# A change to a kernel

A Trainium2 kernel in Tile. Each change is traced through the code before it is run; then its result is given, and at the end why.

## The inputs

From the reference program:

~~~python
D_MODEL = 1024
BATCH = 1
SEQ = 256
DEPTH = 2
MEM_LEN = 256
EPS = 1e-6
D_FF = 2816
CONV_WIDTH = 3
CONV_CH = D_MODEL // 2
SWA_HEADS = 8
SWA_KV_HEADS = 2
SWA_HEAD_DIM = 64
WINDOW = 128
MOBA_HEADS = 8
MOBA_KV_HEADS = 4
MOBA_HEAD_DIM = D_MODEL // MOBA_HEADS
MOBA_BLOCK = 256
MOBA_TOPK = 3
MOBA_Q_CHUNK = 16
REL_BUCKETS = 32
REL_MAX_DIST = 128
REL_HEADS = SWA_HEADS
XA_HEADS = 4
XA_HEAD_DIM = 128
XA_W = XA_HEADS * XA_HEAD_DIM
N_EVEN = (DEPTH + 1) // 2
N_ODD = DEPTH // 2
SWA_Q_W = SWA_HEADS * SWA_HEAD_DIM
SWA_KV_W = SWA_KV_HEADS * SWA_HEAD_DIM
EVEN_IN = 3 * CONV_CH + SWA_Q_W + 2 * SWA_KV_W
EVEN_MIX = CONV_CH + SWA_Q_W
MOBA_Q_W = MOBA_HEADS * MOBA_HEAD_DIM
MOBA_KV_W = MOBA_KV_HEADS * MOBA_HEAD_DIM
ODD_IN = MOBA_Q_W + 2 * MOBA_KV_W
kernel_name = 'hybrid_shortconv_swa_moba_macaron'
_drawn_inputs = setup_inputs
def setup_inputs(seed: int = 0) -> dict:
    key = jax.random.key(seed)
    ks = jax.random.split(key, 32)
    f32 = jnp.float32
    def w(k, shape, fan_in):
        return jax.random.normal(k, shape, f32) * fan_in ** -0.5
    def gain(k, shape):
        return 1.0 + 0.02 * jax.random.normal(k, shape, f32)
    return {
        'x': jax.random.normal(ks[0], (BATCH, SEQ, D_MODEL), f32),
        'mem': jax.random.normal(ks[1], (BATCH, MEM_LEN, D_MODEL), f32),
        'ffn1_norm': gain(ks[2], (DEPTH, D_MODEL)),
        'ffn1_w_gate': w(ks[3], (DEPTH, D_MODEL, D_FF), D_MODEL),
        'ffn1_w_up': w(ks[4], (DEPTH, D_MODEL, D_FF), D_MODEL),
        'ffn1_w_down': w(ks[5], (DEPTH, D_FF, D_MODEL), D_FF),
        'mix_norm': gain(ks[6], (DEPTH, D_MODEL)),
        'ev_w_in': w(ks[7], (N_EVEN, D_MODEL, EVEN_IN), D_MODEL),
        'ev_conv_w': w(ks[8], (N_EVEN, CONV_WIDTH, CONV_CH), CONV_WIDTH),
        'ev_sinks': 0.5 * jax.random.normal(ks[9], (N_EVEN, SWA_HEADS), f32),
        'ev_w_out': w(ks[10], (N_EVEN, EVEN_MIX, D_MODEL), EVEN_MIX),
        'od_w_in': w(ks[11], (N_ODD, D_MODEL, ODD_IN), D_MODEL),
        'od_w_out': w(ks[12], (N_ODD, MOBA_Q_W, D_MODEL), MOBA_Q_W),
        'rel_bias': 0.2 * jax.random.normal(ks[13], (REL_BUCKETS, REL_HEADS), f32),
        'xa_norm': gain(ks[14], (DEPTH, D_MODEL)),
        'xa_w_q': w(ks[15], (DEPTH, D_MODEL, XA_W), D_MODEL),
        'xa_w_kv': w(ks[16], (DEPTH, D_MODEL, 2 * XA_W), D_MODEL),
        'xa_w_o': w(ks[17], (DEPTH, XA_W, D_MODEL), XA_W),
        'mem_norm': gain(ks[18], (D_MODEL,)),
        'ffn2_norm': gain(ks[19], (DEPTH, D_MODEL)),
        'ffn2_w_gate': w(ks[20], (DEPTH, D_MODEL, D_FF), D_MODEL),
        'ffn2_w_up': w(ks[21], (DEPTH, D_MODEL, D_FF), D_MODEL),
        'ffn2_w_down': w(ks[22], (DEPTH, D_FF, D_MODEL), D_FF),
        'final_norm': gain(ks[23], (D_MODEL,)),
    }
def setup_inputs(seed=0):
    import zlib
    import numpy as np
    out = dict(_drawn_inputs(seed))
    spreads = {}
    factors = {'ffn1_norm': 4.157,
     'ev_sinks': 5.402,
     'xa_norm': 8.0,
     'mem_norm': 8.0,
     'ffn2_norm': 6.158,
     'final_norm': 2.901}
    for name, (base, spread) in spreads.items():
        noise = np.random.default_rng([zlib.crc32(name.encode()), seed]).standard_normal(out[name].shape)
        drawn = base * np.exp(spread * noise) if base else spread * noise
        out[name] = __import__('jax').numpy.asarray(drawn.astype(out[name].dtype))
    for name, factor in factors.items():
        out[name] = (out[name] * factor).astype(out[name].dtype)
    return out
~~~

## The kernel

This version passes the check below. Parts that the changes do not touch are left out, as marked.

~~~python
import heapq
import math
from collections import deque
from contextlib import ExitStack
from itertools import chain
import numpy as np
import concourse.bacc as bacc
import concourse.bass as bass
import concourse.tile as tile
from concourse import mybir
from concourse.bass_utils import run_bass_kernel_spmd
from concourse.masks import make_identity
F32 = mybir.dt.float32
F32R = mybir.dt.float32r
AF = mybir.ActivationFunctionType
ALU = mybir.AluOpType
AX = mybir.AxisListType
PSUM = bass.MemoryType.PSUM
DRAM = bass.MemoryType.DRAM
P = 128
D = 1024
KT = D // P
S = 256
FF = 2816
FT = FF // P
DEPTH = 2
EPS = 1e-6
NEG = -1e30
BUCKETS = 32
MAX_DIST = 128
WINDOW = 128
WARM = 8
BLK = 8
CHUNK = 16
SIDE = 4
FIRST = KT * SIDE
STEP = S + SIDE * P
NTILES = 4 * (2 * KT * FT + FT * KT) + KT * 18 + KT * KT + KT * 16 + KT * KT + 2 * (KT * 12 + 4 * KT)
NORMS = ["ffn1_norm", "mix_norm", "xa_norm", "ffn2_norm"]
VCOL = {(n, l): (i * DEPTH + l) * KT for i, n in enumerate(NORMS) for l in range(DEPTH)}
# ... lines 41 to 43 left out
NVEC = VCOL["sinks"] + 8
class Stream:
    AHEAD_BLOCKS = 4
    AHEAD_CHUNKS = 3
    BUFS = 5
    def __init__(self, nc, pool, first, src):
        self.nc, self.pool, self.first, self.src = nc, pool, first, src
        self.order = []
        self.raw, self.split = {}, {}
        self.n_loaded = FIRST // BLK
        self.n_split = 0
        self.due = deque()
        self.n_due = 0
        self.fine = False
        self.part = None
        self.pin = None
    def _raw(self):
        return self.pool.tile([P, CHUNK * P], F32, name="raw", bufs=4)
    def load_first(self):
        rows = []
        for k in range(KT):
            if k % 2 == 0:
                t = self.raw[k // 2] = self._raw()
            o = k % 2 * STEP
            cuts = (0, S + P, STEP) if k == 0 else (0, STEP)
            for i, j in zip(cuts, cuts[1:]):
                (self.nc.scalar if k == 1 else self.nc.sync).dma_start(t[:, o + i:o + j], self.first[k][:, i:j])
            rows.append(t[:, o:o + S])
        return rows
    def chunk_of(self, b):
        if b * BLK < FIRST:
            return b, (S, STEP + S)
        c, o = divmod(b * BLK - FIRST, CHUNK)
        return FIRST // BLK + c, (o * P, (o + BLK // 2) * P)
    def _load_to(self, n):
        while self.n_loaded < min(n, FIRST // BLK + (NTILES - FIRST) // CHUNK):
            c = self.n_loaded
            t = self.raw[c] = self._raw()
            self.nc.sync.dma_start(t, self.src[c - FIRST // BLK])
            self.n_loaded += 1
    def _due_to(self, n):
        while self.n_due < min(n, NTILES // BLK):
            self.due.append(self.n_due)
            self.n_due += 1
    def begin(self):
        b = self.due.popleft()
        c, (left, right) = self.chunk_of(b)
        self._load_to(c + 1)
        hi = self.pool.tile([P, BLK * P], F32R, name="whi", bufs=self.BUFS)
        lo = self.pool.tile([P, BLK * P], F32R, name="wlo", bufs=self.BUFS)
        self.split[b] = (hi, lo)
        self.split.pop(b - self.BUFS, None)
        self.n_split = b + 1
        return hi, lo, self.raw[c], left, right
    def piece(self, block, i, j):
        hi, lo, raw, left, right = block
        o = left + i * P if i < BLK // 2 else right + (i - BLK // 2) * P
        src, at = raw[:, o:o + (j - i) * P], slice(i * P, j * P)
        for ins in (self.nc.scalar.activation(hi[:, at], src, AF.Copy),
                    self.nc.vector.tensor_tensor(lo[:, at], src, hi[:, at].bitcast(F32), op=ALU.subtract)):
            if self.pin:
                self.pin(ins)
    def step(self):
        if self.part:
            self.piece(self.part, BLK // 2, BLK)
            self.part = None
        elif self.due:
            self.part = self.begin()
            self.piece(self.part, 0, BLK // 2)
    def fill(self):
        if self.part:
            self.step()
        if not self.due:
            return
        block = self.begin()
        cuts = (0, BLK // 2, BLK) if self.fine else (0, BLK)
        for i, j in zip(cuts, cuts[1:]):
            self.piece(block, i, j)
    def flush(self):
        while self.due or self.part:
            self.fill()
    def take(self, name, layer, row, col, n=1, rows=1, other=None):
# ... lines 126 to 138 left out
        if self.part and self.n_split == b + 1 and o + n > BLK // 2:
            self.step()
        hi, lo = self.split[b]
        return hi[:, o * P:(o + n) * P], lo[:, o * P:(o + n) * P]
class Order:
    def __init__(self):
        self.t = 0.0
        self.tasks = []
        self.n = 0
    def after(self, delay, fn, cost):
        heapq.heappush(self.tasks, (self.t + delay, self.n, fn, cost))
        self.n += 1
# ... lines 151 to 167 left out
    def _task(self):
        _, _, fn, cost = heapq.heappop(self.tasks)
        self.t += cost
        fn()
def always():
    return 0.0
def paired(t):
    return t.rearrange("p (b a) -> p a b", b=2)
def halves(t):
    return t.rearrange("p (b a) -> p b a", b=2)
def unpaired(ps):
    return ps.rearrange("p (a b) -> p b a", b=2)
class Split:
    def __init__(self, t):
        v = t.rearrange("p (b m a) -> p b m a", b=2, m=2)
        self.v, self.hi, self.lo = v, v[:, :, 0], v[:, :, 1]
        self.both = paired(t)
        self.high, self.low = self.both[:, :P], self.both[:, P:]
def build(nc, tc, ctx, a):
    consts = ctx.enter_context(tc.tile_pool(name="consts", bufs=1))
    wpool = ctx.enter_context(tc.tile_pool(name="wpool", bufs=1))
    act = ctx.enter_context(tc.tile_pool(name="act", bufs=1))
    psum = ctx.enter_context(tc.tile_pool(name="psum", bufs=1, space=PSUM))
    dram = ctx.enter_context(tc.tile_pool(name="dram", bufs=1, space=DRAM))
    def acc_tile():
        return psum.tile([P, 512], F32, name="acc", bufs=4)
    def sc_tile():
        return psum.tile([P, 512], F32, name="sc", bufs=2)
    def tr_tile():
        return psum.tile([P, 512], F32, name="tr", bufs=2)
    def w1():
        return act.tile([P, S], F32, name="w1", bufs=8)
    def w2():
        return act.tile([P, 512], F32, name="w2", bufs=6)
    def p2():
        return act.tile([P, 512], F32R, name="p2", bufs=4)
    x = consts.tile([P, KT, S], F32, name="x")
    vecs = consts.tile([P, NVEC], F32, name="vecs")
    warm = consts.tile([P, P], F32, name="warm")
    nc.vector.memset(warm, 0.0)
    ws = Stream(nc, wpool, a["w0"], a["w"])
    nc.scalar.dma_start(vecs, a["vecs"])
    first_rows = ws.load_first()
    ws._load_to(ws.n_loaded + 1)
    ident = consts.tile([P, P], F32, name="ident")
    make_identity(nc, ident)
    ones = consts.tile([P, 1], F32, name="ones")
    nc.gpsimd.memset(ones, 1.0)
    mhalf = consts.tile([P, 2], F32, name="mhalf")
    nc.gpsimd.memset(mhalf, -0.5)
    nc.scalar.activation(act.tile([P, 2], F32, name="ms", bufs=2), warm[:, :2], AF.Silu)
    zeros = nc.const_aps.tensor_like(0.0, warm)
    pt = tr_tile()
    for _ in range(WARM):
        nc.tensor.matmul(pt[:, :P], zeros, zeros, start=True, stop=True)
    pe = Order()
    def col(key, k):
        c = VCOL[key] + k
        return vecs[:, c:c + 1]
    class Normed:
        pass
    def new_normed(key, name, n_bufs, keep=False):
        n = Normed()
        n.key = key
        n.x = [None] * KT
        n.name, n.n_bufs = name, n_bufs
        n.acc = None
        n.ready = False
        n.waiting = []
        n.keep = keep
        return n
    def normed_tile(n, k, src, stream=None):
        g = col(n.key, k)
        n.x[k] = x2 = Split(act.tile([P, 2 * S], F32R, name=n.name, bufs=n.n_bufs))
        nc.scalar.activation(x2.hi, halves(src), AF.Copy, scale=g)
        nc.vector.scalar_tensor_tensor(x2.lo, halves(src), g, x2.hi.bitcast(F32), op0=ALU.mult, op1=ALU.subtract)
        if stream is not None:
            squares(n, k, stream)
    def squares(n, k, stream):
        if k < KT - 2:
            if k % 2 == 0:
                return
            sq = w2()
            nc.scalar.activation(sq, stream[:, k - 1:k + 1].rearrange("p k s -> p (k s)"), AF.Square)
            if k == 1:
                n.acc = sq
            else:
                nc.vector.tensor_tensor(n.acc, n.acc, sq, op=ALU.add)
            if k == KT - 3:
                two, n.acc = n.acc, act.tile([P, S], F32, name="sqacc", bufs=2)
                nc.vector.tensor_tensor(n.acc, two[:, :S], two[:, S:], op=ALU.add)
        else:
            sq = act.tile([P, S], F32, name="sq", bufs=1)
            nc.scalar.activation(sq, stream[:, k], AF.Square)
            nc.vector.tensor_tensor(n.acc, n.acc, sq, op=ALU.add)
    def norm_scale(n, delay=2300, unpin=False, wide=True, turn=True):
        def sums():
            pt = tr_tile()
            ms = act.tile([P, 2], F32, name="ms", bufs=2)
            for t in range(2):
                part = n.acc[:, t * P:(t + 1) * P]
                if turn:
                    nc.tensor.transpose(pt[:, t * P:(t + 1) * P], part, ident)
                else:
                    nc.tensor.matmul(pt[:, t:t + 1], part, ones, start=True, stop=True)
            if turn:
                nc.vector.tensor_reduce(ms, halves(pt[:, :S]), axis=AX.X, op=ALU.add)
            nc.vector.tensor_scalar(ms, ms if turn else pt[:, :2], 1.0 / D, EPS, op0=ALU.mult, op1=ALU.add)
            n.rcol = act.tile([P, 2], F32, name="rcolm" if n.keep else "rcol", bufs=1 if n.keep else 2)
            nc.gpsimd.tensor_tensor(n.rcol, ms, mhalf, op=ALU.pow)
            pe.after(*((2200, spread, 120) if wide else (1400, known, 0)))
        def spread():
            pt = tr_tile()
            for t in range(2):
                nc.tensor.transpose(pt[:, t * P:(t + 1) * P], n.rcol[:, t:t + 1].to_broadcast([P, P]), ident)
            n.rbc = act.tile([P, S], F32, name="rbcm" if n.keep else "rbc", bufs=1 if n.keep else 2)
            nc.scalar.activation(n.rbc, pt[:, :S], AF.Copy)
            known()
        def known():
            n.ready = True
            ws.fine = False
            if unpin:
                ws.pin = None
            for fn in n.waiting:
                fn()
            n.waiting = []
        pe.after(delay, sums, 250)
    def when_scaled(n, fn):
        if n.ready:
            fn()
        else:
            n.waiting.append(fn)
    def mm(ps, w, x2, start, stop):
        nc.tensor.matmul(ps, w[0], x2.both, start=start, stop=False)
        nc.tensor.matmul(ps[:, :S], w[1], x2.high, start=False, stop=stop)
    def mm_narrow(ps, w, x2, start, stop):
        nc.tensor.matmul(ps[:, :S], w[0], x2.high, start=start, stop=False)
        nc.tensor.matmul(ps[:, :S], w[0], x2.low, start=False, stop=False)
        nc.tensor.matmul(ps[:, :S], w[1], x2.high, start=False, stop=stop)
    def join(out, ps):
        nc.scalar.activation(halves(out), unpaired(ps[:, S:]), AF.Copy)
        nc.vector.tensor_tensor(halves(out), unpaired(ps[:, :S]), halves(out), op=ALU.add)
        return out
    def copied(out, ps):
        nc.scalar.activation(halves(out), unpaired(ps[:, :S]), AF.Copy)
        return out
    def group(name, layer, c, n, evac, scaled=True):
        cell = []
        def part(ks):
            def go():
                if ks[0] == 0:
                    cell.append(acc_tile())
                ps = cell[0]
                for k in ks:
                    mm_narrow(ps, ws.take(name, layer, k * P, c), n.x[k], k == 0, k == KT - 1)
                if ks[-1] == KT - 1:
                    src = unpaired(ps[:, :S])
                    if not scaled:
                        evac(src)
                        return
                    if not n.ready:
                        src = halves(w1())
                        nc.scalar.activation(src, unpaired(ps[:, :S]), AF.Copy)
                    when_scaled(n, lambda: evac(src))
            return always, go, len(ks) * 327
        return [part(range(4)), part(range(4, 8))]
    def group_tok(name, layer, c, n, evac):
        ps = []
        def part(ks):
            def go():
                if ks[0] == 0:
                    ps.extend(acc_tile() for _ in range(2))
                for k in ks:
                    wh, wl = (paired(w) for w in ws.take(name, layer, k * P, c, 4))
                    for t in range(2):
                        xh, xl = (n.x[k].v[:, t, h] for h in range(2))
                        nc.tensor.matmul(ps[t], xh, wh, start=k == 0, stop=False)
                        nc.tensor.matmul(ps[t], xh, wl, start=False, stop=False)
                        nc.tensor.matmul(ps[t], xl, wh, start=False, stop=k == KT - 1)
                if ks[-1] == KT - 1:
                    when_scaled(n, lambda: evac(ps))
            return always, go, len(ks) * 1300
        return [part(range(k, k + 2)) for k in range(0, KT, 2)]
    def add_to_x(j, part, nxt):
        nc.vector.tensor_tensor(halves(x[:, j]), part, halves(x[:, j]), op=ALU.add)
        normed_tile(nxt, j, x[:, j], x)
    def split_into(x2, src):
        nc.scalar.activation(x2.hi, src, AF.Copy)
        nc.vector.tensor_tensor(x2.lo, src, x2.hi.bitcast(F32), op=ALU.subtract)
        return x2
    def h_tile():
        return Split(act.tile([P, 2 * S], F32R, name="h", bufs=FT))
    def split_tile(src):
        return split_into(h_tile(), src)
    def split_all(parts):
        for hi, _, src in parts:
            nc.scalar.activation(hi, src, AF.Copy)
        for hi, lo, src in parts:
            nc.vector.tensor_tensor(lo, src, hi.bitcast(F32), op=ALU.subtract)
    def to_tokens(out):
        tok = dram.tile([S, D], F32, name="tok")
        to = tok.rearrange("(c i) (k p j) -> p k i c j", i=32, p=4, j=32)
        for k in range(0, KT, 2):
            t = act.tile([P, 2 * S], F32, name="q2", bufs=2)
            tc.keep_in_program_order(nc.vector.transpose(t, x[:, k:k + 2].rearrange("p k s -> p (k s)")))
            for p in range(4):
                for i in range(2):
                    tc.keep_in_program_order(nc.gpsimd.dma_start(
                        to[p, k + i], t[32 * p:32 * p + 32, i * S:(i + 1) * S].rearrange("i (c j) -> i c j", j=32)))
        nc.gpsimd.dma_start(out, tok.rearrange("(u q) f -> q u f", u=2))
    def ffn(which, layer, n, nxt, first=False, last=False):
        h = [None] * FT
        gate, up = f"{which}_w_gate", f"{which}_w_up"
        def turned_back(f0, s, c):
            t = act.tile([P, 8 * c * 32], F32, name=("v", "k2")[f0 // 4 % 2], bufs=1)
            to = t.rearrange("p (b u c i) -> p u c b i", b=4, u=2, c=c)
            for u in range(2):
                nc.vector.transpose(to[:, u], s[u].rearrange("p (c b j) -> p c b j", c=c, b=4))
            d = dram.tile([P, 8 * c * 32], F32, name="turn", bufs=2)
            nc.gpsimd.dma_start(d, t)
            for b in range(4):
                nc.gpsimd.dma_start(t[32 * b:32 * b + 32].rearrange("j (a x) -> j a x", a=4),
                                   d.rearrange("(a j) (b x) -> b j a x", a=4, b=4)[b])
            back = t.rearrange("p (a u c i) -> p c u a i", a=4, u=2, c=c)
            def split():
                for i in range(c):
                    h[f0 + i] = x2 = h_tile()
                    hi, lo = (m.rearrange("p u (a i) -> p u a i", a=4) for m in (x2.hi, x2.lo))
                    tc.keep_in_program_order(nc.scalar.activation(hi, back[:, i], AF.Copy))
                    tc.keep_in_program_order(nc.vector.tensor_tensor(lo, back[:, i], hi.bitcast(F32), op=ALU.subtract))
            pe.after(22000, split, 0)
        def rows_of(name, c, bank, evac, other=None):
            ps = []
            def part(ks):
                def go():
                    if ks[0] == 0:
                        ps.extend(bank() for _ in range(2))
                    for k in ks:
                        wh, wl = (paired(w) for w in ws.take(name, layer, k * P, c, 4, other=other))
                        for u in range(2):
                            xh, xl = (n.x[k].v[:, u, m] for m in range(2))
                            nc.tensor.matmul(ps[u], xh, wh, start=k == 0, stop=False)
                            nc.tensor.matmul(ps[u], xh, wl, start=False, stop=False)
                            nc.tensor.matmul(ps[u], xl, wh, start=False, stop=k == KT - 1)
                    ws.flush()
                    if ks[-1] == KT - 1:
                        when_scaled(n, lambda: evac(ps))
                return always, go, len(ks) * 1300
            return [part(range(k, k + 2)) for k in range(0, KT, 2)]
        def hidden(f0):
            state = {}
            def r(u):
                return n.rcol[:, u:u + 1]
            def gated(ps):
                state["s"] = [w2() for _ in range(2)]
                for u in range(2):
                    nc.scalar.activation(state["s"][u], ps[u], AF.Silu, scale=r(u))
            def product(ps):
                for u, t in enumerate(state["s"]):
                    nc.vector.scalar_tensor_tensor(t, ps[u], r(u), t, op0=ALU.mult, op1=ALU.mult)
                turned_back(f0, state["s"], 4)
            def both(ps):
                ts = [w2()[:, :S] for _ in range(2)]
                for u, t in enumerate(ts):
                    g, v = ps[u].rearrange("p (a b) -> p b a", b=2)[:, 0], ps[u].rearrange("p (a b) -> p b a", b=2)[:, 1]
                    nc.scalar.activation(t, g, AF.Silu, scale=r(u))
                    nc.vector.scalar_tensor_tensor(t, v, r(u), t, op0=ALU.mult, op1=ALU.mult)
                turned_back(f0, ts, 2)
            if f0 + 4 > FT:
                return rows_of(gate, f0 * P, acc_tile, both, up)
            return (rows_of(gate, f0 * P, sc_tile if f0 // 4 % 2 else acc_tile, gated) +
                    rows_of(up, f0 * P, acc_tile, product))
        def have(ks):
            return lambda: math.inf if any(h[k] is None for k in ks) else 0.0
        def down(j, ks, cell):
            def go():
                if ks[0] == 0:
                    cell.append((sc_tile if j in (4, 5) else acc_tile)())
                ps = cell[0]
                ws.fine = j == KT - 1
                for k in ks:
                    w = ws.take(f"{which}_w_down", layer, k * P, j * P)
                    (mm_narrow if ws.fine else mm)(ps, w, h[k], k == 0, k == FT - 1)
                if ks[-1] == FT - 1:
                    for part in (ps[:, :S],) if ws.fine else (ps[:, :S], ps[:, S:]):
                        nc.vector.scalar_tensor_tensor(halves(x[:, j]), unpaired(part), 0.5, halves(x[:, j]),
                                                       op0=ALU.mult, op1=ALU.add)
                    normed_tile(nxt, j, x[:, j], x)
                ws.flush()
            return have(ks), go, len(ks) * 327
        def downs():
            cells = [[] for _ in range(KT)]
            cuts = (0, FT // 4 * 4 - 4, FT // 4 * 4, FT)
            return ([down(j, range(*cut), cells[j]) for cut in zip(cuts, cuts[1:]) for j in range(4)] +
                    [down(j, range(FT), cells[j]) for j in range(4, KT)])
        def down_tok():
            late = 2 * (ws.BUFS - 1)
            pss, got, mean = {}, {}, [EPS, EPS]
            def part(fs, *regions):
                c = regions[0][1] // 512
                def go():
                    for f in fs:
                        if (f, c) not in got:
                            got[f, c] = ws.take(f"{which}_w_down", layer, f * P, c * 512, 4)
                        for reg in regions:
                            u, c0, c1 = reg
                            if f == 0:
                                pss[reg] = (sc_tile if c == 1 and c1 - c0 == 512 else acc_tile)()[:, :c1 - c0]
                            ps = pss[reg]
                            wh, wl = (paired(w)[:, (c0 - c * 512) // 2:(c1 - c * 512) // 2] for w in got[f, c])
                            hh, hl = (h[f].v[:, u, m] for m in range(2))
                            nc.tensor.matmul(ps, hh, wh, start=f == 0, stop=False)
                            nc.tensor.matmul(ps, hh, wl, start=False, stop=False)
                            nc.tensor.matmul(ps, hl, wh, start=False, stop=f == FT - 1)
                    if fs[-1] == FT - 1:
                        for u, c0, c1 in regions:
                            evac_tok(u, slice(c0, c1), pss[u, c0, c1])
                return have(fs), go, sum(len(fs) * (c1 - c0) * 654 // 512 for _, c0, c1 in regions)
            def evac_tok(u, at, ps):
                y = xtok[:, u, at]
                nc.vector.scalar_tensor_tensor(y, ps, 0.5, y, op0=ALU.mult, op1=ALU.add)
                ms = act.tile([P, 1], F32, name="mean", bufs=4)
                junk = w2()[:, :at.stop - at.start]
                nc.vector.tensor_tensor_reduce(junk, y, y, 1.0 / D, mean[u], ALU.mult, ALU.add, ms)
                mean[u] = ms
                if at.stop < D:
                    nc.gpsimd.tensor_tensor(y, y, gfin[:, at], op=ALU.mult)
                    return
                r = act.tile([P, 1], F32, name="rcol", bufs=2)
                nc.gpsimd.tensor_tensor(r, ms, mhalf[:, 0:1], op=ALU.pow)
                nc.vector.tensor_tensor(y, y, gfin[:, at], op=ALU.mult)
                out = a["out"][u * P:(u + 1) * P]
                cuts = (0, 384, 704, D)
                nc.scalar.activation(xtok[:, u, :cuts[1]], xtok[:, u, :cuts[1]], AF.Copy, scale=r)
                nc.scalar.dma_start(out[:, :cuts[1]], xtok[:, u, :cuts[1]])
                for i, j in zip(cuts[1:], cuts[2:]):
                    nc.vector.tensor_scalar(xtok[:, u, i:j], xtok[:, u, i:j], r, None, op0=ALU.mult)
                    nc.sync.dma_start(out[:, i:j], xtok[:, u, i:j])
            end = range(FT - late, FT)
            right = ((0, 512, D), (1, 512, 768), (1, 768, D))
            return [part(range(i, i + 2), (0, 0, 512), (1, 0, 512)) for i in range(0, FT, 2)] + [
                part(range(FT - late), *right)] + [part(end, reg) for reg in right]
        if first:
            for k in range(KT):
                pe.after(12000 + 1800 * (k // 2), lambda k=k: squares(n, k, x), 0)
        norm_scale(n, 18900 if first else 2300, unpin=True, turn=not first, wide=False)
        if last:
            xtok = act.tile([P, 2, D], F32, name="bias", bufs=1)
            gfin = act.tile([P, D], F32, name="kT", bufs=1)
            src = a["final_norm"]
            nc.sync.dma_start(gfin, bass.AP(tensor=src.tensor, offset=src.offset, ap=[[0, P], [1, D]]))
            when_scaled(n, lambda: pe.after(6000, lambda: to_tokens(xtok), 0))
        ups = [f for f0 in range(0, FT, 4) for f in hidden(f0)]
        pe.run(ups + (down_tok() if last else downs()))
    def small(name):
        return act.tile([P, 2], F32, name=name, bufs=4)
    def normalize(pr, spans, den):
        inv = small("inv")
        nc.vector.reciprocal(inv, den)
        for t, (a0, a1) in enumerate(spans):
            nc.scalar.activation(pr[:, a0:a1], pr[:, a0:a1], AF.Copy, scale=inv[:, t:t + 1])
    CAUSAL = ((0, P), (P, 3 * P))
    FULL = ((0, S), (S, 2 * S))
    def softmax(pss, bias, sink):
        pr = w2()
        neg, den = small("neg"), small("den")
        for t, (a0, a1) in enumerate(CAUSAL):
            view = halves if len(pss[t].shape) == 3 else lambda v: v
            b = bias[:, :] if t else bias[:, P:]
            nc.vector.tensor_tensor_reduce(view(pr[:, a0:a1]), pss[t], view(b), -1.0,
                                           -NEG if sink is None else sink[1], ALU.add, ALU.min, neg[:, t:t + 1])
        for t, (a0, a1) in enumerate(CAUSAL):
            nc.scalar.activation(pr[:, a0:a1], pr[:, a0:a1], AF.Exp, bias=neg[:, t:t + 1], scale=-1.0,
                                 accum_out=den[:, t:t + 1])
        if sink is not None:
            es = small("es")
            nc.scalar.activation(es, neg, AF.Exp, bias=sink[0])
            ws.fill()
            nc.vector.tensor_tensor(den, den, es, op=ALU.add)
# ... lines 547 to 550 left out
    def q2_tile():
        return Split(act.tile([P, 2 * S], F32R, name="q2", bufs=2))
    def attend_all(n, q2, k2, v2, values, done):
        state = {}
        def go_scores():
            ps = state["ps"] = sc_tile()
            for t in range(2):
                out = ps[:, t * S:(t + 1) * S]
                qh, ql = (q2.v[:, t, m] for m in range(2))
                nc.tensor.matmul(out, qh, k2.high, start=True, stop=False)
                nc.tensor.matmul(out, qh, k2.low, start=False, stop=False)
                nc.tensor.matmul(out, ql, k2.high, start=False, stop=True)
            when_scaled(n, soft)
        def soft():
# ... lines 565 to 568 left out
            for t, (a0, a1) in enumerate(FULL):
                nc.scalar.activation(halves(pr[:, a0:a1]), unpaired(ps[:, a0:a1]), AF.Exp, bias=neg[:, t:t + 1],
                                     scale=n.rs[:, t:t + 1], accum_out=den[:, t:t + 1])
            ws.step()
# ... lines 573 to 581 left out
            state["p"] = pr
            pe.after(4300, go_turn, 450)
        def go_turn():
            if len(turned) > 1:
                pe.after(500, go_turn, 0)
                return
            turned.append(True)
# ... lines 589 to 597 left out
            state["pT"] = [m.rearrange("p (b u a) -> p u a b", b=2, u=2) for m in (hi, lo)]
            pe.after(2200, go_weigh, 680)
        def go_weigh():
            if values() > pe.t:
                pe.after(min(values() - pe.t, 1300), go_weigh, 0)
                return
            turned.pop()
# ... lines 605 to 612 left out
            ws.step()
        pe.after(1000, go_scores, 680)
    turned = []
    def weigh_two(prs, v2, store, delay):
        state = {}
        def go_turn():
            if turned:
                pe.after(400, go_turn, 0)
                return
            turned.append(True)
# ... lines 623 to 634 left out
            state["pT"] = (paired(hi), paired(lo)), (end.high, end.low)
            pe.after(1600, go_weigh, 1000)
        def go_weigh():
            turned.clear()
            out = tr_tile()
            for t, (ph, pl) in enumerate(state["pT"]):
                ps = out if t == 0 else out[:, S:]
                vh, vl = v2(t)
                nc.tensor.matmul(ps, vh, ph, start=t == 0, stop=False)
                nc.tensor.matmul(ps, vh, pl, start=False, stop=False)
                nc.tensor.matmul(ps, vl, ph, start=False, stop=t == 1)
            store(out.rearrange("p (q s) -> p s q", s=2))
            ws.flush()
        pe.after(delay, go_turn, 700)
    def attend_causal(q, k2, bias, prs):
        def go_scores():
            q2 = split_into(q2_tile(), halves(q))
            ps = sc_tile()
            for t, (out, kh, kl) in enumerate(((ps[:, :P], k2.hi[:, 0], k2.lo[:, 0]), (ps[:, P:3 * P], k2.high, k2.low))):
                qh, ql = (q2.v[:, t, m] for m in range(2))
                nc.tensor.matmul(out, qh, kh, start=True, stop=False)
                nc.tensor.matmul(out, qh, kl, start=False, stop=False)
                nc.tensor.matmul(out, ql, kh, start=False, stop=True)
            prs.append(softmax([ps[:, :P], unpaired(ps[:, P:3 * P])], bias, None))
        pe.after(1400, go_scores, 680)
    def attend_two(q, k2, v2, biases, sinks, done):
        state = {}
# ... lines 662 to 674 left out
        def store(out):
            x2 = h_tile()
            parts = [(slice(64 * s, 64 * s + 64), out[64 * s:64 * s + 64, s]) for s in range(2)]
            split_all([(x2.hi[r], x2.lo[r], halves(src)) for r, src in parts])
            done(x2)
        pe.after(1400, go_scores, 1000)
    def out_proj(name, layer, o, nxt, early):
        n_k = len(o)
        fillers = []
        for js, cuts in ((range(0, 4), (0, *early, n_k)), (range(4, 8), (0, n_k))):
            ps = {}
            for part, j in [(range(*cut), j) for cut in zip(cuts, cuts[1:]) for j in js]:
                def ready(part=part):
                    got = [o[k] for k in part]
                    return math.inf if any(g is None for g in got) else max(g[1] for g in got)
                def go(j=j, part=part, ps=ps):
                    if part[0] == 0:
                        ps[j] = acc_tile()
                    for k in part:
                        mm_narrow(ps[j], ws.take(name, layer, k * P, j * P), o[k][0], k == 0, k == n_k - 1)
                    if part[-1] == n_k - 1:
                        add_to_x(j, unpaired(ps[j][:, :S]), nxt)
                        ws.flush()
                fillers.append((ready, go, len(part) * 327))
        return fillers
    line = dram.tile([2, 8, 384], F32, name="line")
    dists = dram.tile([2, P, 8, 384], F32, name="dists")
    def make_bias(behind):
        t = act.tile([8, 768 + BUCKETS + 1], F32, name="kT", bufs=1)
        by, tab = t[:, :768], t[:, 768:]
        nc.gpsimd.tensor_copy(tab[:, :1], behind[:8, :1])
        nc.gpsimd.dma_start(tab, a["table"])
        w, near = 384, S - BUCKETS // 2
        for col, i, j in runs():
            if i < near:
                nc.gpsimd.tensor_copy(by[:, w + i:w + j], tab[:, col:col + 1].to_broadcast([8, j - i]))
        nc.gpsimd.tensor_copy(by[:, w + near:w + S], tab[:, BUCKETS // 2:BUCKETS])
        for i, j in ((0, S - WINDOW), (w + S, w + 384)):
            nc.gpsimd.tensor_copy(by[:, i:j], tab[:, BUCKETS:].to_broadcast([8, j - i]))
        nc.gpsimd.tensor_copy(by[:, S - WINDOW:w], by[:, w + S - WINDOW:])
        nc.gpsimd.dma_start(line.rearrange("w h i -> h w i"), by.rearrange("h (w i) -> h w i", w=2))
        for i in range(2):
            nc.gpsimd.dma_start(dists[i], bass.AP(tensor=line.tensor, offset=line.offset + i * 8 * 384,
                                                  ap=[[0, P], [1, 8 * 384]]).rearrange("p (h i) -> p h i", h=8))
    def load_bias(which):
        t = act.tile([P, 8, 256], F32, name="bias", bufs=1)
        nc.gpsimd.dma_start(t, bass.AP(tensor=dists.tensor, offset=dists.offset + which * P * 8 * 384 + 127,
                                       ap=[[8 * 384 - 1, P], [384, 8], [1, 256]]))
        return t
    made = {}
    def k_groups(name, layer, c, n, k2):
        def evac(h):
            def fn(t):
                k = w1()
                nc.vector.tensor_tensor(halves(k), t, halves(n.rbc), op=ALU.mult)
                split_into(k2[h], halves(k))
            return fn
        return [f for h in range(4) for f in group(name, layer, c + h * P, n, evac(h))]
    def v_group(name, layer, c, n, vh, vl):
        def evac(pss):
            for t, ps in enumerate(pss):
                r = n.rcol[:, t:t + 1]
                nc.scalar.activation(vh[:, t], ps, AF.Copy, scale=r)
                nc.vector.scalar_tensor_tensor(vl[:, t], ps, r, vh[:, t].bitcast(F32), op0=ALU.mult, op1=ALU.subtract)
        return group_tok(name, layer, c, n, evac)
    def mem_v_group(layer, half, vh, vl):
        at = slice(half * S, (half + 1) * S)
        ps = []
        def evac(t):
            r = mn.rcol[:, t:t + 1]
            nc.scalar.activation(vh[:, t, at], ps[t], AF.Copy, scale=r)
            nc.vector.scalar_tensor_tensor(vl[:, t, at], ps[t], r, vh[:, t, at].bitcast(F32), op0=ALU.mult, op1=ALU.subtract)
        def part(k0):
            def go():
                if k0 == 0:
                    ps.extend(acc_tile()[:, :S] for _ in range(2))
                w = [[paired(w) for w in ws.take("xa_w_kv", layer, k * P, 512 + half * S, 4, 2)] for k in (k0, k0 + 2)]
                for t in range(2):
                    for k in range(k0, k0 + 4):
                        xh, xl = (mn.x[k].v[:, t, m] for m in range(2))
                        wh, wl = (w[:, k % 2 * P:(k % 2 + 1) * P] for w in w[(k - k0) // 2])
                        nc.tensor.matmul(ps[t], xh, wh, start=k == 0, stop=False)
                        nc.tensor.matmul(ps[t], xh, wl, start=False, stop=False)
                        nc.tensor.matmul(ps[t], xl, wh, start=False, stop=k == KT - 1)
                    if k0 + 4 == KT:
                        evac(t)
                if k0 + 4 == KT:
                    made[layer, half] = pe.t + 1300
            return always, go, 8 * 3 * 112
        return [part(0), part(4)]
    def collector(o, i):
        def done(t):
            o[i] = (t, pe.t + 900)
        return done
    def kv2_tiles():
        k = act.tile([P, 4 * S], F32R, name="kT", bufs=1)
        for s in range(4):
            r = slice(64 * (1 - s % 2), 64 * (1 - s % 2) + 64)
            nc.gpsimd.memset(k[r, s * S:(s + 1) * S].bitcast(F32), 0.0)
        v = act.tile([P, 2 * S], F32R, name="v", bufs=1)
        return (k[:, :2 * S], k[:, 2 * S:]), (v[:, :S], v[:, S:])
    def even_mixer(n, nxt, bias, sinks, kv2, extra):
        k2, v2 = kv2
        o = [None] * 8
        def evac_k(t):
            kT = w1()
            nc.vector.tensor_tensor(halves(kT), t, halves(n.rbc), op=ALU.mult)
            for s in range(2):
                r, at = slice(64 * s, 64 * s + 64), slice(s * S, (s + 1) * S)
                nc.scalar.activation(k2[0][r, at], kT[r], AF.Copy)
                nc.vector.tensor_tensor(k2[1][r, at], kT[r], k2[0][r, at].bitcast(F32), op=ALU.subtract)
        def evac_v(t):
            vT = w1()
            nc.vector.tensor_tensor(halves(vT), t, halves(n.rbc), op=ALU.mult)
            def go():
                pt = tr_tile()
                for i in range(2):
                    nc.tensor.transpose(pt[:, i * P:(i + 1) * P], vT[:, i * P:(i + 1) * P], ident)
                nc.scalar.activation(v2[0], pt[:, :S], AF.Copy)
                nc.vector.tensor_tensor(v2[1], pt[:, :S], v2[0].bitcast(F32), op=ALU.subtract)
            pe.after(800, go, 150)
        def evac_q(i):
            def fn(t):
                q = w1()
                nc.vector.scalar_tensor_tensor(halves(q), t, 64 ** -0.5, halves(n.rbc), op0=ALU.mult, op1=ALU.mult)
                attend_two(q, k2, lambda t: [v[:, t * P:(t + 1) * P] for v in v2], [bias[:, i], bias[:, i + 4]],
                           [[t[:, h:h + 1] for t in sinks] for h in (i, i + 4)], collector(o, 4 + i))
            return fn
        conv = {}
        def evac_c(c):
            def fn(t):
                conv[c] = act.tile([P, S], F32, name="cg", bufs=1)
                nc.scalar.activation(halves(conv[c]), t, AF.Copy)
            return fn
        def square_scale():
            n.rsq = act.tile([P, S], F32, name="sq", bufs=1)
            nc.scalar.activation(n.rsq, n.rbc, AF.Square)
        def evac_u(c):
            def fn(t):
                u = w1()
                nc.vector.tensor_tensor(halves(u), t, halves(n.rsq), op=ALU.mult)
                cv = act.tile([P, S + 2], F32, name="cv", bufs=2)
                nc.gpsimd.memset(cv[:, :2], 0.0)
                nc.gpsimd.tensor_tensor(cv[:, 2:], u, conv[c], op=ALU.mult)
                conv[c] = cv
            return fn
        def evac_b(c):
            def fn(t):
                cv = conv[c]
                taps = [col("conv", j * 4 + c) for j in range(3)]
                b = w1()
                nc.vector.tensor_tensor(halves(b), t, halves(n.rbc), op=ALU.mult)
                y = w1()
                nc.scalar.activation(y, cv[:, :S], AF.Copy, scale=taps[0])
                nc.vector.scalar_tensor_tensor(y, cv[:, 1:S + 1], taps[1], y, op0=ALU.mult, op1=ALU.add)
                nc.vector.scalar_tensor_tensor(y, cv[:, 2:S + 2], taps[2], y, op0=ALU.mult, op1=ALU.add)
                nc.vector.tensor_tensor(y, y, b, op=ALU.mult)
                collector(o, c)(split_tile(halves(y)))
                ws.flush()
            return fn
        W = "ev_w_in"
        f = group(W, 0, 2048, n, evac_k) + group(W, 0, 2176, n, evac_v)
        for i in range(4):
            f += group(W, 0, 1536 + i * P, n, evac_q(i))
        for c in range(4):
            f += group(W, 0, 512 + c * P, n, evac_c(c), scaled=False) + group(W, 0, 1024 + c * P, n, evac_u(c))
            f += group(W, 0, c * P, n, evac_b(c))
        when_scaled(n, square_scale)
        norm_scale(n)
        pe.run(f + extra + out_proj("ev_w_out", 0, o, nxt, ()))
    def odd_mixer(n, nxt, bias, extra):
        k2 = [h_tile() for _ in range(4)]
        vh, vl = (act.tile([P, 2, 512], F32R, name=name, bufs=1) for name in ("kT", "v"))
        o = [None] * 8
        prs = [[] for _ in range(4)]
        def evac_q(h):
            c, s = divmod(h, 2)
            def store(out):
                tiles = [h_tile() for _ in range(2)]
                split_all([(t.hi, t.lo, halves(out[:, i])) for i, t in enumerate(tiles)])
                for i, t in enumerate(tiles):
                    collector(o, 2 * c + i)(t)
            def fn(t):
                q = w1()
                nc.vector.scalar_tensor_tensor(halves(q), t, 128 ** -0.5, halves(n.rbc), op0=ALU.mult, op1=ALU.mult)
                attend_causal(q, k2[c], bias[:, h], prs[c])
                if s == 1:
                    weigh_two(prs[c], lambda t: [v[:, t, c * P:(c + 1) * P] for v in (vh, vl)], store, 6600)
            return fn
        W = "od_w_in"
        f = k_groups(W, 0, 1024, n, k2) + v_group(W, 0, 1536, n, vh, vl)
        for h in range(8):
            f += group(W, 0, h * P, n, evac_q(h))
        norm_scale(n)
        pe.run(f + extra + out_proj("od_w_out", 0, o, nxt, (6,)))
    def memory(layer, n, nxt, k2):
        o = [None] * 4
        v2 = act.tile([P, 2, 2, 512], F32R, name="bias", bufs=1)
        def scale():
            n.rs = small("rs")
            nc.vector.tensor_scalar(n.rs, n.rcol, 128 ** -0.5, None, op0=ALU.mult)
        def evac_q(h):
            def fn(t):
                at = slice(h * P, (h + 1) * P)
                attend_all(n, split_into(q2_tile(), t), k2[h], lambda u: (v2[:, 0, u, at], v2[:, 1, u, at]),
                           lambda: made.get((layer, h // 2), math.inf), collector(o, h))
                ws.step()
            return fn
        when_scaled(n, scale)
        norm_scale(n, wide=False, turn=False)
        ws.pin = tc.keep_in_program_order
        f = [group("xa_w_q", layer, h * P, n, evac_q(h), scaled=False) for h in range(4)]
        v = [mem_v_group(layer, i, v2[:, 0], v2[:, 1]) for i in range(2)]
        pe.run(f[0] + f[1] + v[0] + f[2] + f[3] + v[1] + out_proj("xa_w_o", layer, o, nxt, (2, 3)))
    xn = lambda key: new_normed(key, "x", KT)
    n = xn(("ffn1_norm", 0))
    ws._due_to(ws.AHEAD_BLOCKS)
    for k in range(KT):
        normed_tile(n, k, first_rows[k])
        if k % 2 == 0:
            block = ws.begin()
        cuts = (0, 1, SIDE) if k == 0 else (0, SIDE)
        for i, j in zip(cuts, cuts[1:]):
            ws.piece(block, k % 2 * SIDE + i, k % 2 * SIDE + j)
        if k == KT // 2 - 1:
            nc.gpsimd.tensor_copy(x[:, 0, :1], block[1][:, :1].bitcast(F32))
            nc.sync.dma_start(x, a["xT"])
    ws._load_to(ws.n_loaded + 1)
    nxt = xn(("mix_norm", 0))
    early = {}
    nsinks = consts.tile([P, 8], F32, name="nsinks")
    def biases():
        nc.vector.tensor_scalar(nsinks, vecs[:, VCOL["sinks"]:VCOL["sinks"] + 8], -1.0, None, op0=ALU.mult)
        make_bias(n.rcol)
        early["bias"] = load_bias(0)
    mn = new_normed("mem_norm", "h", FT, keep=True)
    def load_mem():
        mem = wpool.tile([P, KT, S], F32, name="raw", bufs=4)
        nc.sync.dma_start(mem, a["memT"])
        return mem
    def mem_scale():
        mem = load_mem()
        for k in range(KT):
            squares(mn, k, mem)
        norm_scale(mn, 30000, turn=False)
    pe.after(30000, biases, 0)
    pe.after(60000, mem_scale, 0)
    ffn("ffn1", 0, n, nxt, first=True)
    bias, sinks = early["bias"], (vecs[:, VCOL["sinks"]:VCOL["sinks"] + 8], nsinks)
    def mem_keys(layer):
        k2 = act.tile([P, 4, 2 * S], F32R, name="k2", bufs=1)
        keys[layer] = [Split(k2[:, h]) for h in range(4)]
        pe.after(9000, lambda: [normed_tile(mn, k, m[:, k]) for m in [load_mem()] for k in range(KT)], 0)
        return k_groups("xa_w_kv", layer, 0, mn, keys[layer])
    keys = {}
    n, nxt = nxt, xn(("xa_norm", 0))
    even_mixer(n, nxt, bias, sinks, kv2_tiles(), mem_keys(0))
    n, nxt = nxt, xn(("ffn2_norm", 0))
    memory(0, n, nxt, keys[0])
    bias = load_bias(1)
    n, nxt = nxt, xn(("ffn1_norm", 1))
    ffn("ffn2", 0, n, nxt)
    n, nxt = nxt, xn(("mix_norm", 1))
    ffn("ffn1", 1, n, nxt)
    n, nxt = nxt, xn(("xa_norm", 1))
    odd_mixer(n, nxt, bias, mem_keys(1))
    n, nxt = nxt, xn(("ffn2_norm", 1))
    memory(1, n, nxt, keys[1])
    ffn("ffn2", 1, nxt, None, last=True)
    assert len(ws.order) == NTILES, (len(ws.order), NTILES)
    return ws.order
def runs():
    n = 255 - np.arange(S)
    exact = BUCKETS // 2
    nf = np.maximum(n, 1).astype(np.float32)
    large = exact + (np.log(nf / np.float32(exact)) / np.float32(math.log(MAX_DIST / exact))
                     * np.float32(BUCKETS - exact)).astype(np.int32)
    bucket = np.where(n < exact, n, np.minimum(large, BUCKETS - 1))
    cuts = [0] + [i for i in range(1, S) if bucket[i] != bucket[i - 1]] + [S]
    return [(BUCKETS - 1 - int(bucket[i]), i, j) for i, j in zip(cuts, cuts[1:])]
def tokens_last(m):
    return np.ascontiguousarray(m.reshape(S, KT, P).transpose(2, 1, 0))
def kernel(**inputs):
    inp = {k: np.asarray(v) for k, v in inputs.items()}
    nc = bacc.Bacc("TRN2", target_bir_lowering=False, num_devices=1)
    shapes = {"w0": (KT, P, STEP), "w": ((NTILES - FIRST) // CHUNK, P, CHUNK * P), "xT": (P, KT, S), "memT": (P, KT, S), "vecs": (P, NVEC), "final_norm": (1, D),
              "table": (8, BUCKETS + 1)}
    a = {k: nc.dram_tensor(f"in_{k}", s, F32, kind="ExternalInput").ap() for k, s in shapes.items()}
    a["out"] = nc.dram_tensor("out", (S, D), F32, kind="ExternalOutput").ap()
    with tile.TileContext(nc, schedule_with_timeline_sim=True) as tc, ExitStack() as ctx:
        order = build(nc, tc, ctx, a)
    heads = np.concatenate([np.r_[i * 64:i * 64 + 64, (i + 4) * 64:(i + 4) * 64 + 64] for i in range(4)])
    cols = np.r_[0:1536, 1536 + heads, 2048:2304]
    rows = np.r_[0:512, 512 + heads]
    w = {k: inp[k] for k in inp if "_w_" in k}
    w["ev_w_in"] = inp["ev_w_in"][:, :, cols]
    w["ev_w_out"] = inp["ev_w_out"][:, rows]
    xT = tokens_last(inp["x"][0])
    first = np.empty((KT, P, STEP), inp["x"].dtype)
    first[:, :, :S] = xT.transpose(1, 0, 2)
    stream = np.empty(((NTILES - FIRST) // CHUNK, P, CHUNK, P), inp["x"].dtype)
    for i, (name, layer, r, c, step) in enumerate(order):
        t = w[name][layer, r:r + P, c:c + P * step:step]
        if i < FIRST:
            o = S + i % SIDE * P
            first[i // SIDE, :, o:o + P] = t
        else:
            stream[(i - FIRST) // CHUNK, :, (i - FIRST) % CHUNK] = t
    vecs = [inp[n][l].reshape(KT, P) for n in NORMS for l in range(DEPTH)]
    vecs += [inp["mem_norm"].reshape(KT, P)]
    vecs += [inp["ev_conv_w"][0].reshape(12, P)]
    table = np.full((8, BUCKETS + 1), NEG, inp["x"].dtype)
    table[:, :BUCKETS] = inp["rel_bias"][::-1].T
    sinks = np.repeat(inp["ev_sinks"][:1], P, axis=0)
    arrays = {
        "w0": first,
        "w": stream.reshape(shapes["w"]),
        "xT": xT,
        "memT": tokens_last(inp["mem"][0]),
        "vecs": np.ascontiguousarray(np.concatenate([np.concatenate(vecs).T, sinks], axis=1)),
        "final_norm": inp["final_norm"].reshape(1, D),
        "table": table,
    }
    r = run_bass_kernel_spmd(nc, [{f"in_{k}": v for k, v in arrays.items()}], core_ids=[0])
    return r.results[0]["out"].reshape(1, S, D)
~~~

## The check

Each version is built for the chip and then run in the instruction-level simulator with its race detector on. The run must end, and the outputs must be finite and agree with the reference within bounds. A version can fail by a data race, a semaphore race, a deadlock, NaN or inf, wrong values, a read of memory that it has not written, or a refusal by the build. The simulator fills memory that was never written with NaN and refuses most reads of bytes that still belong to an earlier tile. Tile gives a tile its slot at its first write; tiles of one tag take their slots in the order in which the code first writes them, while other ready work may be reordered; a deadlock over slots is found when the kernel is built.

## Change 1, to the kernel above

~~~diff
--- before.py
+++ after.py
@@ -275,7 +275,7 @@
             nc.vector.tensor_scalar(ms, ms if turn else pt[:, :2], 1.0 / D, EPS, op0=ALU.mult, op1=ALU.add)
             n.rcol = act.tile([P, 2], F32, name="rcolm" if n.keep else "rcol", bufs=1 if n.keep else 2)
             nc.gpsimd.tensor_tensor(n.rcol, ms, mhalf, op=ALU.pow)
-            pe.after(*((2200, spread, 120) if wide else (1400, known, 0)))
+            pe.after(*((12000 if n.keep else 2200, spread, 120) if wide else (1400, known, 0)))
         def spread():
             pt = tr_tile()
             for t in range(2):
@@ -395,7 +395,7 @@
                     hi, lo = (m.rearrange("p u (a i) -> p u a i", a=4) for m in (x2.hi, x2.lo))
                     tc.keep_in_program_order(nc.scalar.activation(hi, back[:, i], AF.Copy))
                     tc.keep_in_program_order(nc.vector.tensor_tensor(lo, back[:, i], hi.bitcast(F32), op=ALU.subtract))
-            pe.after(22000, split, 0)
+            pe.after(34000 if f0 < FT // 4 * 4 - 4 else 22000, split, 0)
         def rows_of(name, c, bank, evac, other=None):
             ps = []
             def part(ks):
~~~

### Trace

1. Hunks, in order.
   - Hunk 1, `sums`: with `wide`, `spread` is queued 12000 after `sums` for a kept norm (only `mn`), and 2200 otherwise. It touches the `tr` PSUM tag, `rcolm`, `rbcm` and the `ready` flag of `mn`.
   - Hunk 2, `turned_back`: `split` is queued at 34000 if `f0 < FT // 4 * 4 - 4`, else 22000. FT = 22, so the bound is 16: f0 = 0, 4, 8, 12 get 34000, and 16 and 20 keep 22000. It touches tags `v`, `k2` (bufs=1), `h` (bufs=22) and the moment `h[f0 + i]` stops being None. No shape or index changes.

2. Hunk 1: can `mn.rbc` be read before `spread` writes it? `mem_scale` runs at 60000, `sums` near 90000 and `spread` now near 102000. The readers are the evacuations of `k_groups("xa_w_kv", ...)`, which pass through `when_scaled(n, ...)`. `known()` sets `n.ready` only after the activation writes `n.rbc`. `mem_v_group` reads `mn.rcol` without that guard, but `rcol` is written in `sums`, which did not move. `spread` takes its `tr_tile()` inside itself, so no bank is held for longer.

3. `known` of `mn` also sets `ws.fine = False`, now about 10000 later. Does it land in the last down column? That column starts after ups of 5 * 20800 + 10400 = 114400, so 102000 still lies inside the ups. Closed.

4. Hunk 2: when does each staging tag come round? `name=("v", "k2")[f0 // 4 % 2]` gives 0:v, 4:k2, 8:v, 12:k2, 16:v, 20:k2, one buffer each. A normal `hidden(f0)` is gate plus up, each four parts of `len(ks) * 1300` = 2600, so 20800. f0 = 20 meets `if f0 + 4 > FT`, which yields one `rows_of` only: 10400.

5. First trip, f0 = 0: `turned_back` at about 23650, once `known()` of the norm has run, `split` at about 57650, next `v` user (f0 = 8) at about 62650. The reads are emitted first. f0 = 4 to f0 = 12 is again 41600 > 34000. f0 = 8 to f0 = 16 is also 41600. These three close.

6. f0 = 12 to f0 = 20: let T be the moment of `turned_back(12)`. `turned_back(16)` comes at T + 20800 and `turned_back(20)` at T + 20800 + 10400 = T + 31200. The split of 12 is due at T + 34000. Before the change it was due at T + 22000, ahead of T + 31200. Queued tasks add in ffn1 of layer 0 only 250 for `sums` of `mn` and 120 for `spread`: T + 31570, still earlier. The body of `run` is left out. The printed up fillers return `always`, so nothing in them asks time to jump past 34000. The same spacing holds in all four FFNs.

7. What is emitted in that order? First `nc.vector.transpose(to[:, u], ...)` writes the new `k2` tile. Afterwards come the reads of the old one: the activation of `back[:, i]` and the subtraction `tensor_tensor(lo, back[:, i], ...)`. The new tile gets its slot at its first write, which needs the sole slot of `k2` to be released. Release of the old tile depends on all its accessors, including these later reads. Thus the transpose waits for split(12).

8. Could the scheduler simply move split(12) ahead of the blocked transpose? Its data are ready, as its DMAs were emitted at T, and ordinary ready work may be reordered. But both instructions are wrapped in `tc.keep_in_program_order(...)`. On VectorE the subtraction then has to stay behind the transposes of f0 = 20, which stand earlier in the code. Transpose(20) waits for the `k2` slot, the slot waits for subtract(12), and subtract(12) waits for its place behind transpose(20). That is a cycle. The helper's body is not printed. If it ordered wrapped instructions only among themselves, split(12) could be hoisted and the cycle would vanish.

9. Might this be a stale read instead? The release covers the late readers, so the slot is not handed over early. Neither a race nor overwritten data comes first.

10. Remaining places: `h` has 22 slots and the splits still run in order 0, 4, 8, 12, 16, 20, since 16's is due at T + 42800 and 20's at T + 53200. The `turn` tag has two buffers, and its last read is emitted inside `turned_back`. Fillers in `downs` or `down_tok` are held by `have(ks)` until h exists. All close.

11. Weighing: the only fault is the one-slot `k2` staging tile, reused 31200 after f0 = 12 while its pinned readers come at 34000. The cycle should be found when the kernel is built, as a deadlock over slots. The remaining doubt is the reach of `keep_in_program_order`.

Verdict before the run: it deadlocks (chance of passing: 9 in 100).

### Result

The version deadlocked.

~~~text
DeadlockException: Deadlock detected!
Tile cv_2510 (needed by I-2511, InstMemset from kernel.py::817) is waiting for a slot of tag 'cv' (without tag= or offset=, a tile's tag is its name) of pool 'act' (bufs=2); all of that tag's slots are held by cv_2292, cv_2404.
Tile k2_1133 (needed by I-1134, InstStreamTranspose from kernel.py::385) is waiting for a slot of tag 'k2' (without tag= or offset=, a tile's tag is its name) of pool 'act' (bufs=1); all of that tag's slots are held by k2_869.
Tile raw_1386 (needed by I-1387, InstDMACopy from kernel.py::82) is waiting for a slot of tag 'raw' (without tag= or offset=, a tile's tag is its name) of pool 'wpool' (bufs=4); all of that tag's slots are held by raw_1198, raw_1253, raw_1296, raw_1344.
Tile whi_1291 (needed by I-1293, InstActivation from kernel.py::102) is waiting for a slot of tag 'whi' (without tag= or offset=, a tile's tag is its name) of pool 'wpool' (bufs=5); all of that tag's slots are held by whi_1089, whi_1123, whi_1193, whi_1236, whi_1287.
If the tiles on a line above must be live at the same time, raise bufs= for their tag or give some of them another tag.
  line 964, in kernel: with tile.TileContext(nc, schedule_with_timeline_sim=True) as tc, ExitStack() as ctx:
~~~

## Trying a fix

Steps 6 to 8 already found this: k2_1133, needed by I-1134 (InstStreamTranspose), is the tile of f0 = 20, and k2_869, which holds the single slot, is that of f0 = 12. The split of 12 must come before T + 31200; only its delay is at fault.

~~~diff
--- before.py
+++ after.py
@@ -396,5 +396,5 @@
                     tc.keep_in_program_order(nc.scalar.activation(hi, back[:, i], AF.Copy))
                     tc.keep_in_program_order(nc.vector.tensor_tensor(lo, back[:, i], hi.bitcast(F32), op=ALU.subtract))
-            pe.after(34000 if f0 < FT // 4 * 4 - 4 else 22000, split, 0)
+            pe.after(34000 if f0 < FT // 4 * 4 - 8 else 22000, split, 0)
         def rows_of(name, c, bank, evac, other=None):
             ps = []
~~~

The bound becomes 12, so f0 = 12 returns to 22000, ahead of the reuse at T + 31200. Groups 0, 4 and 8 keep 34000, against reuse after 41600 (about 39000 for group 0 in ffn1 of layer 0). The splits stay in order, since 8 is due 8800 before 12. No tile or buffer is added, and hunk 1 stays. The waits on cv, raw and whi are expected to be consequences; a second fault hidden by the first is the remaining risk, and a small one. Chance of passing: 91 in 100.

The patched version passed the check.

The run confirms that returning f0 = 12 to 22000 cures the deadlock for the check; the patched version was not run on a chip. It gives up the longer delay for that group in all four FFNs, keeps 34000 for 0, 4 and 8, and adds no order or buffer. That k2_869 belongs to f0 = 12 was inferred from the spacing, as the message names no f0. Hunk 1 was not tested alone, and no other place needs mending.

## Why change 1 failed

The rule that decides the case: a tile of a one-slot tag gets its slot only at its first write, once the earlier tile's last reader has let it go. A reader that the code writes after that first write, and that is pinned in program order behind it on the same engine, can never free the slot. The pinning is read from the helper's name, as its body is not printed. Before the change, the delay of 22000 put the split ahead of the next use of its tag, even over the short last trip.

On a chip. The build stops while the instructions are being ordered, so no program exists and nothing reaches a chip.

The trace in hindsight. The forecast was right. Step 6 decided it, and steps 7 and 8 turned the order into a cycle. Step 6 relied on the left-out body of `run`, and step 8 on the unprinted helper; the deadlock fits what both steps assumed, since the split was not hoisted past the blocked transpose. The passing run of the patched version, which moves back only the split of f0 = 12, bears out step 5, where the pairs 41600 apart close with 34000. It also keeps the 12000 delay of `spread`, which the message does not name.

To carry over. When a delayed reader of a one-slot tile is pushed later, compare its delay with the shortest gap to the next first write of that tag, including the shorter last trip, and check whether the reader is pinned in program order.
